# A change to a kernel

A Trainium2 kernel in Tile. Each change is traced through the code before it is run; then its result is given, and at the end why.

## The inputs

From the reference program:

~~~python
D_MODEL = 2048
BATCH = 1
SEQ = 512
DEPTH = 1
EPS = 1e-6
GM_HEADS = 8
GM_HEAD_DIM = 128
GM_W = GM_HEADS * GM_HEAD_DIM
GM_CHUNK = 128
ML_HEADS = 4
ML_QK_DIM = 128
ML_V_DIM = 256
ML_QK_W = ML_HEADS * ML_QK_DIM
ML_W = ML_HEADS * ML_V_DIM
ML_CHUNK = 128
ML_CONV = 4
MIX_W = GM_W + ML_W
SPLITS = [GM_W, GM_W, ML_QK_W, ML_QK_W, ML_W, ML_W, ML_HEADS, ML_HEADS]
PROJ_W = sum(SPLITS)
PEER_HEADS = 8
PEER_QDIM = 128
PEER_HALF = PEER_QDIM // 2
N_KEYS = 128
N_EXPERTS = N_KEYS * N_KEYS
PEER_TOPK = 16
PEER_TOKENS = 128
kernel_name = "hymba_gmlp_mlstm_peer_layer"
_drawn_inputs = setup_inputs
def setup_inputs(seed: int = 0) -> dict:
    key = jax.random.key(seed)
    ks = jax.random.split(key, 24)
    f32 = jnp.float32
    nrm = lambda k, shp, s: jax.random.normal(k, shp, f32) * s
    gain = lambda k, n: 1.0 + 0.02 * jax.random.normal(k, (n,), f32)
    tri = jnp.tril(jnp.ones((GM_CHUNK, GM_CHUNK), f32))
    return {
        "x": jax.random.normal(ks[0], (BATCH, SEQ, D_MODEL), f32),
        "norm1_g": gain(ks[1], D_MODEL),
        "w_in": nrm(ks[2], (D_MODEL, PROJ_W), D_MODEL ** -0.5),
        "gm_vnorm_g": gain(ks[3], GM_W),
        "w_spatial": nrm(ks[4], (GM_HEADS, GM_CHUNK, GM_CHUNK), 0.5 * GM_CHUNK ** -0.5) * tri,
        "b_spatial": 1.0 + 0.01 * jax.random.normal(ks[5], (GM_HEADS, GM_CHUNK), f32),
        "ml_conv_w": nrm(ks[6], (ML_CONV, 2 * ML_QK_W), ML_CONV ** -0.5),
        "ml_conv_b": nrm(ks[7], (2 * ML_QK_W,), 0.01),
        "ml_b_i": nrm(ks[8], (ML_HEADS,), 0.1),
        "ml_b_f": jnp.linspace(3.0, 6.0, ML_HEADS, dtype=f32) + nrm(ks[9], (ML_HEADS,), 0.1),
        "gm_out_g": gain(ks[10], GM_W),
        "ml_out_g": gain(ks[11], ML_W),
        "w_out": nrm(ks[12], (MIX_W, D_MODEL), MIX_W ** -0.5),
        "norm2_g": gain(ks[13], D_MODEL),
        "peer_wq": nrm(ks[14], (D_MODEL, PEER_HEADS * PEER_QDIM), D_MODEL ** -0.5),
        "peer_k1": nrm(ks[15], (PEER_HEADS, N_KEYS, PEER_HALF), PEER_HALF ** -0.5),
        "peer_k2": nrm(ks[16], (PEER_HEADS, N_KEYS, PEER_HALF), PEER_HALF ** -0.5),
        "peer_u": nrm(ks[17], (N_EXPERTS, D_MODEL), D_MODEL ** -0.5),
        "peer_v": nrm(ks[18], (N_EXPERTS, D_MODEL), (PEER_HEADS * PEER_TOPK) ** -0.5),
        "final_g": gain(ks[19], D_MODEL),
    }
def setup_inputs(seed=0):
    import zlib
    import numpy as np
    out = dict(_drawn_inputs(seed))
    spreads = {}
    factors = {'gm_vnorm_g': 64.0,
     'b_spatial': 64.0,
     'ml_conv_b': 8.0,
     'ml_b_i': 64.0,
     'gm_out_g': 19.48,
     'ml_out_g': 18.525,
     'norm2_g': 32.398,
     'final_g': 8.401}
    for name, (base, spread) in spreads.items():
        noise = np.random.default_rng([zlib.crc32(name.encode()), seed]).standard_normal(out[name].shape)
        drawn = base * np.exp(spread * noise) if base else spread * noise
        out[name] = __import__('jax').numpy.asarray(drawn.astype(out[name].dtype))
    for name, factor in factors.items():
        out[name] = (out[name] * factor).astype(out[name].dtype)
    return out
~~~

## The kernel

This version passes the check below.

~~~python
from contextlib import ExitStack
import concourse.bass as bass
import concourse.tile as tile
from concourse import mybir
from concourse._compat import with_exitstack
from concourse.masks import make_identity
F32 = mybir.dt.float32
F32R = mybir.dt.float32r
I32 = mybir.dt.int32
U32 = mybir.dt.uint32
AF = mybir.ActivationFunctionType
ALU = mybir.AluOpType
AX = mybir.AxisListType
PSUM = bass.MemoryType.PSUM
P = 128
T = 512
NT = T // P
D = 2048
KD = D // P
EPS = 1e-6
GH = 8
MH = 4
MV = 256
NP = 8
KP = KD // NP
TOPK = 16
NEG = -3.0e38
BIG = 1.0e30
KSCALE = float(P) ** -0.5
@with_exitstack
def layer(ctx, tc, a, out, dbg=None):
    nc = tc.nc
    dbg = dbg or {}
    def row_bc(src, n):
        return bass.AP(tensor=src.tensor, offset=src.offset, ap=[[0, P], [1, n]])
    def pool(stack, name, bufs=1, side="left"):
        return stack.enter_context(tc.tile_pool(name=name, bufs=bufs, side=side, reuse_waits="tile"))
    keep = pool(ctx, "keep")
    tiny = pool(ctx, "tiny", 4)
    wstack = ExitStack()
    W = {"pool": pool(wstack, "wpool"), "raw": 4, "part": 2}
    ps = ctx.enter_context(tc.tile_pool(name="ps", bufs=4, space=PSUM))
    def bank(tag, name):
        return ps.tile([P, 512], F32, tag=tag, name=name)
    def rstd(dst, ssq, n):
        m = ssq.shape[-1]
        v = tiny.tile([P, 32], F32, tag="rs_v", name="rs_v")[:, :m]
        r = tiny.tile([P, 32], F32, tag="rs_r", name="rs_r")[:, :m]
        t = tiny.tile([P, 32], F32, tag="rs_t", name="rs_t")[:, :m]
        nc.vector.tensor_scalar(v, ssq, 1.0 / n, EPS, op0=ALU.mult, op1=ALU.add)
        nc.scalar.activation(r, v, AF.Sqrt)
        nc.vector.reciprocal(r, r)
        nc.vector.tensor_tensor(t, r, r, op=ALU.mult)
        nc.vector.tensor_tensor(t, t, v, op=ALU.mult)
        nc.vector.tensor_scalar(t, t, -0.5, 1.5, op0=ALU.mult, op1=ALU.add)
        nc.vector.tensor_tensor(dst, r, t, op=ALU.mult)
    def split(src, hi, lo):
        nc.scalar.activation(hi, src, AF.Copy)
        nc.vector.tensor_tensor(lo, src, hi.bitcast(F32), op=ALU.subtract)
    def weight_piece(src, w=KP * 512):
        raw = W["pool"].tile([P, KP * 512], F32, tag="raw", name="raw", bufs=W["raw"])[:, :w]
        hi = W["pool"].tile([P, KP * 512], F32R, tag="whi", name="whi", bufs=W["part"])[:, :w]
        lo = W["pool"].tile([P, KP * 512], F32R, tag="wlo", name="wlo", bufs=W["part"])[:, :w]
        if len(src.shape) == 3:
            j = src.shape[1]
            raw, hi, lo = [z.rearrange("p (j d) -> p j d", j=j) for z in (raw, hi, lo)]
        nc.sync.dma_start(raw, src)
        split(raw, hi, lo)
        return hi, lo
    def mm3(o, sh, sl, mh, ml, start, stop):
        nc.tensor.matmul(o, sh, mh, start=start, stop=False)
        nc.tensor.matmul(o, sh, ml, start=False, stop=False)
        return nc.tensor.matmul(o, sl, mh, start=False, stop=stop)
    ident = keep.tile([P, P], F32, name="ident")
    make_identity(nc, ident)
    zero = keep.tile([P, P], F32, name="zero")
    nc.vector.memset(zero, 0.0)
    tri = keep.tile([P, P], F32, name="tri")
    nc.gpsimd.affine_select(out=tri, in_=zero, pattern=[[1, P]], compare_op=ALU.is_ge,
                            fill=BIG, base=0, channel_multiplier=-1)
    th_stack, xs_stack = ExitStack(), ExitStack()
    tp = pool(th_stack, "tp", side="right")
    Th = tp.tile([P, KD, T], F32R, name="Th")
    Tl = tp.tile([P, KD, T], F32R, name="Tl")
    xp = pool(xs_stack, "xp", side="right")
    with ExitStack() as fx:
        fp = pool(fx, "front", side="right")
        f2 = pool(fx, "front2", 2, side="right")
        g1 = fp.tile([P, KD], F32, name="g1")
        nc.gpsimd.dma_start(g1, a["g1"])
        small = {}
        for n in ("gm_b", "conv_w", "conv_b", "b_if", "g_out", "wsT"):
            small[n] = fp.tile(list(a[n].shape), F32, name=n)
        nc.gpsimd.dma_start(small["b_if"], a["b_if"])
        pg = bank("sm", "pg")
        for j in range(8):
            if j % 4 == 0:
                hi, lo = weight_piece(a["w_gate"][j // 4])
            xr = W["pool"].tile([P, 2, T], F32, tag="raw", name="raw", bufs=W["raw"])
            nc.sync.dma_start(xr, a["xT"][:, 2 * j:2 * j + 2, :])
            for q in range(2):
                k = 2 * j + q
                nc.scalar.activation(Th[:, k, :], xr[:, q, :], AF.Copy, scale=g1[:, k:k + 1])
                nc.vector.scalar_tensor_tensor(Tl[:, k, :], xr[:, q, :], g1[:, k:k + 1], Th[:, k, :].bitcast(F32),
                                               op0=ALU.mult, op1=ALU.subtract)
                c = slice((k % 8) * P, (k % 8 + 1) * P)
                mm3(pg, hi[:, c], lo[:, c], Th[:, k, :], Tl[:, k, :], k == 0, k == KD - 1)
        sq1 = fp.tile([P, NT], F32, name="sq1")
        for t2 in range(2):
            xn = fp.tile([P, 2, D], F32, tag="hm", name="xn")
            nc.scalar.dma_start(xn, a["x"][t2 * 256:(t2 + 1) * 256, :].rearrange("(j p) d -> p j d", p=P))
            for t in range(2):
                nc.scalar.activation(xn[:, t, :], xn[:, t, :], AF.Square,
                                     accum_out=sq1[:, 2 * t2 + t:2 * t2 + t + 1])
        for n in ("gm_b", "conv_w", "conv_b", "g_out", "wsT"):
            nc.gpsimd.dma_start(small[n], a[n])
        gv = fp.tile([P, 1024], F32, name="gv")
        nc.gpsimd.dma_start(gv, row_bc(a["gm_v"], 1024))
        wsT = small["wsT"]
        nc.gpsimd.affine_select(out=wsT, in_=wsT, pattern=[[0, GH], [1, P]], compare_op=ALU.is_ge,
                                fill=0.0, base=0, channel_multiplier=-1)
        r1 = fp.tile([P, NT], F32, name="r1")
        rstd(r1, sq1, D)
        pr = bank("sm", "pr")
        for t in range(NT):
            nc.tensor.matmul(pr[:, t * P:(t + 1) * P], r1[:, t:t + 1].to_broadcast([P, P]), ident,
                             start=True, stop=True)
        rbc = fp.tile([P, T], F32, name="rbc")
        nc.vector.tensor_copy(rbc, pr)
        b_if = small["b_if"]
        rows = fp.tile([4, 8, T], F32, tag="vg", name="rows")
        ig, xf, e, u, ln, t1, b, msk = [rows[:, n, :] for n in range(8)]
        M = fp.tile([4, T], F32, name="M")
        ai = fp.tile([4, T], F32, name="ai")
        nc.vector.tensor_tensor(ig, pg[0:4, :], rbc[0:4, :], op=ALU.mult)
        nc.vector.tensor_scalar(ig, ig, b_if[:, 0:1], None, op0=ALU.add)
        nc.vector.tensor_tensor(xf, pg[32:36, :], rbc[32:36, :], op=ALU.mult)
        nc.vector.tensor_scalar(xf, xf, b_if[:, 1:2], None, op0=ALU.add)
        nc.scalar.activation(e, xf, AF.Abs)
        nc.scalar.activation(e, e, AF.Exp, scale=-1.0)
        nc.vector.tensor_scalar(u, e, 1.0, None, op0=ALU.add)
        nc.scalar.activation(ln, u, AF.Ln)
        nc.vector.tensor_scalar(t1, u, 1.0, None, op0=ALU.subtract)
        nc.vector.tensor_tensor(t1, e, t1, op=ALU.subtract)
        nc.vector.reciprocal(u, u)
        nc.vector.tensor_tensor(t1, t1, u, op=ALU.mult)
        nc.vector.tensor_tensor(ln, ln, t1, op=ALU.add)
        nc.vector.tensor_scalar(xf, xf, -1.0, 0.0, op0=ALU.mult, op1=ALU.max)
        lf = xf
        nc.vector.tensor_tensor(lf, xf, ln, op=ALU.add)
        nc.vector.tensor_scalar(lf, lf, -1.0, None, op0=ALU.mult)
        nc.vector.memset(msk, 1.0)
        for c in range(NT):
            nc.vector.memset(msk[:, c * P:c * P + 1], 0.0)
        nc.vector.tensor_tensor_scan(b, msk, lf, initial=0.0, op0=ALU.mult, op1=ALU.add)
        aa = ig
        nc.vector.tensor_tensor(aa, ig, b, op=ALU.subtract)
        mp = fp.tile([4, NT + 1], F32, name="mp")
        nc.vector.memset(mp[:, 0:1], 0.0)
        for c in range(NT):
            s = slice(c * P, (c + 1) * P)
            nc.vector.tensor_tensor_scan(M[:, s], aa[:, s], aa[:, s], initial=mp[:, c:c + 1],
                                         op0=ALU.max, op1=ALU.max)
            l = (c + 1) * P - 1
            nc.vector.tensor_tensor(mp[:, c + 1:c + 2], b[:, l:l + 1], M[:, l:l + 1], op=ALU.add)
            nc.scalar.activation(ai[:, s], M[:, s], AF.Exp, scale=-1.0, bias=mp[:, c:c + 1])
        mt = b
        nc.vector.tensor_tensor(mt, b, M, op=ALU.add)
        pc = bank("sm", "pc")
        for c in range(NT):
            for n, src in enumerate((aa, mt)):
                o = (2 * c + n) * 4
                nc.tensor.matmul(pc[:, o:o + 4], src[:, c * P:(c + 1) * P], ident[0:4, 0:4],
                                 start=True, stop=True)
        cols = fp.tile([P, NT, 2, 4], F32, name="cols")
        nc.vector.tensor_copy(cols.rearrange("p a b c -> p (a b c)"), pc[:, 0:32])
        floor = fp.tile([P, NT, 4], F32, name="floor")
        nc.scalar.activation(floor, cols[:, :, 1, :], AF.Exp, scale=-1.0)
        qk = xp.tile([P, 8, T], F32, tag="sA", name="qk")
        for ch in range(2):
            pq = [bank("mm", f"pq{ch}_{i}") for i in range(4)]
            for j in range(NP):
                hi, lo = weight_piece(a["w_in"][ch, j])
                for i in range(4):
                    for q in range(KP):
                        k = KP * j + q
                        c = slice(q * 512 + i * P, q * 512 + (i + 1) * P)
                        mm3(pq[i], hi[:, c], lo[:, c], Th[:, k, :], Tl[:, k, :], k == 0, k == KD - 1)
            for i in range(4):
                ct = 4 * ch + i
                pre = f2.tile([P, 3 + T], F32, tag="pre", name="pre")
                nc.vector.memset(pre[:, 0:3], 0.0)
                nc.vector.tensor_tensor(pre[:, 3:], pq[i], rbc, op=ALU.mult)
                cv = f2.tile([P, T], F32, tag="cv", name="cv")
                w = small["conv_w"]
                nc.vector.tensor_scalar(cv, pre[:, 0:T], w[:, ct, 0:1], None, op0=ALU.mult)
                for j in range(1, 4):
                    nc.vector.scalar_tensor_tensor(cv, pre[:, j:j + T], w[:, ct, j:j + 1], cv,
                                                   op0=ALU.mult, op1=ALU.add)
                nc.scalar.activation(qk[:, ct, :], cv, AF.Silu, bias=small["conv_b"][:, ct:ct + 1])
                if ch == 1:
                    nc.vector.tensor_scalar(qk[:, ct, :], qk[:, ct, :], KSCALE, None, op0=ALU.mult)
        def project(ch, evac):
            pn = [bank("mm", f"pn{ch}_{t}") for t in range(NT)]
            for j in range(NP):
                hi, lo = weight_piece(a["w_in"][ch, j])
                for t in range(NT):
                    for q in range(KP):
                        k = KP * j + q
                        c = slice(q * 512, (q + 1) * 512)
                        s = slice(t * P, (t + 1) * P)
                        mm3(pn[t], Th[:, k, s], Tl[:, k, s], hi[:, c], lo[:, c], k == 0, k == KD - 1)
            for t in range(NT):
                evac(t, pn[t])
        mv = xp.tile([P, NT, MH, MV + 1], F32, tag="sB", name="mv")
        for t in range(NT):
            nc.vector.memset(mv[:, t, :, MV:MV + 1], 1.0)
        for hf in range(2):
            def ev(t, p, hf=hf):
                nc.vector.tensor_scalar(mv[:, t, 2 * hf:2 * hf + 2, 0:MV], p.rearrange("p (h v) -> p h v", h=2),
                                        r1[:, t:t + 1], None, op0=ALU.mult)
            project(2 + hf, ev)
        hm = fp.tile([P, NT, 1024], F32, tag="hm", name="hm")
        Cs = fp.tile([P, MH, MV + 1], F32, name="Cs")
        for c in range(NT):
            s = slice(c * P, (c + 1) * P)
            l = P - 1
            mb = bank("sm", f"mb{c}")
            ab = bank("sm", f"ab{c}")
            for h in range(MH):
                sel = ident[0:4, h:h + 1].to_broadcast([4, P])
                nc.tensor.matmul(mb[:, h * P:(h + 1) * P], sel, M[:, s], start=True, stop=True)
                nc.tensor.matmul(ab[:, h * P:(h + 1) * P], sel, ai[:, s], start=True, stop=True)
            mbv = mb.rearrange("p (h t) -> p h t", h=MH)
            abv = ab.rearrange("p (h t) -> p h t", h=MH)
            E = f2.tile([P, MH, P], F32, tag="E", name="E")
            for h in range(MH):
                nc.vector.scalar_tensor_tensor(E[:, h, :], mbv[:, h, :], cols[:, c, 0, h:h + 1], tri,
                                               op0=ALU.subtract, op1=ALU.max)
            nc.scalar.activation(E, E, AF.Exp, scale=-1.0)
            if c > 0:
                qa = f2.tile([P, MH, P], F32, tag="qa", name="qa")
                nc.vector.tensor_tensor(qa, qk[:, 0:4, s], abv, op=ALU.mult)
                ac = f2.tile([P, MH], F32, tag="ac", name="ac")
                nc.vector.tensor_copy(ac, abv[:, :, l])
            pS = bank("sm", f"pS{c}")
            for h in range(MH):
                nc.tensor.matmul(pS[:, h * P:(h + 1) * P], qk[:, 4 + h, s], qk[:, h, s], start=True, stop=True)
            sT = f2.tile([P, MH, P], F32, tag="sT", name="sT")
            nc.vector.tensor_tensor(sT, pS.rearrange("p (h t) -> p h t", h=MH), E, op=ALU.mult)
            if c < NT - 1:
                pk = bank("sm", f"pk{c}")
                for h in range(MH):
                    nc.tensor.transpose(pk[:, h * P:(h + 1) * P], qk[:, 4 + h, s], ident)
                kw = f2.tile([P, MH, P], F32, tag="kw", name="kw")
                for h in range(MH):
                    nc.vector.tensor_scalar(kw[:, h, :], pk[:, h * P:(h + 1) * P], E[:, h, l:l + 1], None,
                                            op0=ALU.mult)
            for h in range(MH):
                pn = bank("sm", f"pn{c}_{h}")[:, 0:MV + 1]
                nc.tensor.matmul(pn, sT[:, h, :], mv[:, c, h, :], start=True, stop=c == 0)
                if c > 0:
                    nc.tensor.matmul(pn, qa[:, h, :], Cs[:, h, :], start=False, stop=True)
                dn = tiny.tile([P, 2], F32, tag="dn", name="dn")
                nc.vector.tensor_copy(dn[:, 0:1], pn[:, MV:MV + 1])
                nc.vector.scalar_tensor_tensor(dn[:, 1:2], dn[:, 0:1], -1.0, floor[:, c, h:h + 1],
                                               op0=ALU.mult, op1=ALU.max)
                nc.vector.tensor_tensor(dn[:, 0:1], dn[:, 0:1], dn[:, 1:2], op=ALU.max)
                nc.vector.reciprocal(dn[:, 1:2], dn[:, 0:1])
                nc.vector.tensor_scalar(hm[:, c, h * MV:(h + 1) * MV], pn[:, 0:MV], dn[:, 1:2], None, op0=ALU.mult)
                if c < NT - 1:
                    pC = bank("sm", f"pC{c}_{h}")[:, 0:MV + 1]
                    nc.tensor.matmul(pC, kw[:, h, :], mv[:, c, h, :], start=True, stop=True)
                    if c == 0:
                        nc.scalar.activation(Cs[:, h, :], pC, AF.Copy)
                    else:
                        nc.vector.scalar_tensor_tensor(Cs[:, h, :], Cs[:, h, :], ac[:, h:h + 1], pC,
                                                       op0=ALU.mult, op1=ALU.add)
        vg = fp.tile([P, NT, 1024], F32, tag="vg", name="vg")
        sqv = fp.tile([P, NT, 2], F32, name="sqv")
        for hf in range(2):
            def ev(t, p, hf=hf):
                o = vg[:, t, hf * 512:(hf + 1) * 512]
                nc.scalar.activation(o, p, AF.Gelu_apprx_tanh, scale=r1[:, t:t + 1])
                nc.scalar.activation(f2.tile([P, T], F32, tag="cv", name="cv"), o, AF.Square, accum_out=sqv[:, t, hf:hf + 1])
            project(4 + hf, ev)
        sv1 = fp.tile([P, NT], F32, name="sv1")
        nc.vector.tensor_tensor(sv1, sqv[:, :, 0], sqv[:, :, 1], op=ALU.add)
        rv = fp.tile([P, NT], F32, name="rv")
        rstd(rv, sv1, 1024)
        for t in range(NT):
            nc.vector.scalar_tensor_tensor(vg[:, t, :], vg[:, t, :], rv[:, t:t + 1], gv, op0=ALU.mult, op1=ALU.mult)
        for h in range(GH):
            px = bank("sm", f"px{h}")
            d = slice(h * P, (h + 1) * P)
            for t in range(NT):
                nc.tensor.matmul(px[:, t * P:(t + 1) * P], wsT[:, h, :], vg[:, t, d], start=True, stop=True)
            nc.vector.tensor_scalar(vg[:, :, d], px.rearrange("p (t d) -> p t d", t=NT),
                                    small["gm_b"][:, h:h + 1], None, op0=ALU.add)
        def head_norm(y, hf, nh, nm):
            w = 512 // nh
            o = hf * 512
            sq = fp.tile([P, NT, nh], F32, name=f"sq_{nm}{hf}")
            for t in range(NT):
                for h in range(nh):
                    nc.scalar.activation(f2.tile([P, T], F32, tag="cv", name="cv")[:, 0:w],
                                         y[:, t, o + h * w:o + (h + 1) * w], AF.Square, accum_out=sq[:, t, h:h + 1])
            rr = fp.tile([P, NT, nh], F32, name=f"rr_{nm}{hf}")
            rstd(rr.rearrange("p a b -> p (a b)"), sq.rearrange("p a b -> p (a b)"), w)
            for h in range(nh):
                for t in range(NT):
                    v = y[:, t, o + h * w:o + (h + 1) * w]
                    nc.vector.tensor_scalar(v, v, rr[:, t, h:h + 1], None, op0=ALU.mult)
        for hf in range(2):
            def ev(t, p, hf=hf):
                o = vg[:, t, hf * 512:(hf + 1) * 512]
                uu = f2.tile([P, 512], F32, tag="cv", name="cv")
                nc.scalar.activation(uu, p, AF.Gelu_apprx_tanh, scale=r1[:, t:t + 1])
                nc.vector.tensor_tensor(o, o, uu, op=ALU.mult)
            project(6 + hf, ev)
            head_norm(vg, hf, 4, "gm")
        for hf in range(2):
            def ev(t, p, hf=hf):
                o = hm[:, t, hf * 512:(hf + 1) * 512]
                uu = f2.tile([P, 512], F32, tag="cv", name="cv")
                nc.scalar.activation(uu, p, AF.Sigmoid, scale=r1[:, t:t + 1])
                nc.vector.tensor_tensor(o, o, uu, op=ALU.mult)
            project(8 + hf, ev)
            head_norm(hm, hf, 2, "ml")
        for k in range(KD):
            y = (vg, hm)[k // 8]
            d = slice((k % 8) * P, (k % 8 + 1) * P)
            py = bank("sm", f"py{k}")
            for t in range(NT):
                nc.tensor.transpose(py[:, t * P:(t + 1) * P], y[:, t, d], ident)
            go = small["g_out"][:, k:k + 1]
            nc.scalar.activation(Th[:, k, :], py, AF.Copy, scale=go)
            nc.vector.scalar_tensor_tensor(Tl[:, k, :], py, go, Th[:, k, :].bitcast(F32),
                                           op0=ALU.mult, op1=ALU.subtract)
        xa = xp.tile([P, 2, D], F32, tag="sA", name="xa")
        xb = xp.tile([P, 2, D], F32, tag="sB", name="xb")
        xs = [xa[:, 0, :], xa[:, 1, :], xb[:, 0, :], xb[:, 1, :]]
        sq2 = keep.tile([P, NT, 4], F32, name="sq2")
        for t in range(NT):
            nc.gpsimd.dma_start(xs[t], a["x"][t * P:(t + 1) * P, :])
        for ch in range(4):
            po = [bank("mm", f"po{ch}_{t}") for t in range(NT)]
            for j in range(NP):
                hi, lo = weight_piece(a["w_out"][ch, j])
                for t in range(NT):
                    for q in range(KP):
                        k = KP * j + q
                        c = slice(q * 512, (q + 1) * 512)
                        s = slice(t * P, (t + 1) * P)
                        mm3(po[t], Th[:, k, s], Tl[:, k, s], hi[:, c], lo[:, c], k == 0, k == KD - 1)
            for t in range(NT):
                o = xs[t][:, ch * 512:(ch + 1) * 512]
                nc.vector.tensor_tensor(o, po[t], o, op=ALU.add)
                nc.scalar.activation(f2.tile([P, T], F32, tag="cv", name="cv"), o, AF.Square,
                                     accum_out=sq2[:, t, ch:ch + 1])
        if "x2" in dbg:
            for t in range(NT):
                nc.sync.dma_start(dbg["x2"][t * P:(t + 1) * P, :], xs[t])
    eidx = keep.tile([P, P], I32, name="eidx")
    gate0 = keep.tile([P, P], F32, name="gate0")
    x2d = [tc.dram_tile([P, D], F32, name=f"x2d{t}") for t in range(NT)]
    h2d = tc.dram_tile([P, D], F32, name="h2d")
    with ExitStack() as mx:
        mid = pool(mx, "mid", side="right")
        g2c = mid.tile([P, KD], F32, name="g2c")
        nc.gpsimd.dma_start(g2c, a["g2c"])
        ss2 = mid.tile([P, NT], F32, name="ss2")
        r2 = mid.tile([P, NT], F32, name="r2")
        nc.vector.tensor_reduce(ss2, sq2, axis=AX.X, op=ALU.add)
        rstd(r2, ss2, D)
        for t in range(NT):
            dg = mid.tile([P, P], F32, name="dg", bufs=2)
            nc.vector.tensor_scalar(dg, ident, r2[:, t:t + 1], None, op0=ALU.mult)
            for kb in range(4):
                pt = bank("sm", f"pt{t}_{kb}")
                s = slice(t * P, (t + 1) * P)
                for q in range(4):
                    k = 4 * kb + q
                    z = pt[:, q * P:(q + 1) * P]
                    nc.tensor.matmul(z, xs[t][:, k * P:(k + 1) * P], dg, start=True, stop=True)
                    nc.scalar.activation(Th[:, k, s], z, AF.Copy, scale=g2c[:, k:k + 1])
                    nc.vector.scalar_tensor_tensor(Tl[:, k, s], z, g2c[:, k:k + 1], Th[:, k, s].bitcast(F32),
                                                   op0=ALU.mult, op1=ALU.subtract)
        g2 = mid.tile([P, D], F32, name="g2")
        nc.gpsimd.dma_start(g2, row_bc(a["g2"], D))
        hn = mid.tile([P, D], F32, name="hn")
        nc.vector.scalar_tensor_tensor(hn, xs[0], r2[:, 0:1], g2, op0=ALU.mult, op1=ALU.mult)
        nc.gpsimd.dma_start(h2d, hn)
        for t in range(NT):
            nc.gpsimd.dma_start(x2d[t], xs[t])
    xs_stack.close()
    rstack = ExitStack()
    rp = pool(rstack, "route", side="right")
    kk = rp.tile([P, 8, 256], F32, name="kk")
    nc.gpsimd.dma_start(kk, a["kk"])
    io16 = rp.tile([P, 16], F32, name="io16")
    nc.gpsimd.iota(io16, pattern=[[1, 16]], base=0, channel_multiplier=0, allow_small_or_imprecise_dtypes=True)
    qp = rp.tile([P, 8, T], F32, name="qp")
    for ch in range(2):
        pq = [bank("mm", f"pw{ch}_{i}") for i in range(4)]
        for j in range(NP):
            hi, lo = weight_piece(a["wq"][ch, j])
            for i in range(4):
                for q in range(KP):
                    k = KP * j + q
                    c = slice(q * 512 + i * P, q * 512 + (i + 1) * P)
                    mm3(pq[i], hi[:, c], lo[:, c], Th[:, k, :], Tl[:, k, :], k == 0, k == KD - 1)
        for i in range(4):
            nc.scalar.activation(qp[:, 4 * ch + i, :], pq[i], AF.Copy)
    wstack.close()
    W["pool"] = pool(ctx, "wpool2")
    W["raw"], W["part"] = 3, 4
    gstack = ExitStack()
    gp = pool(gstack, "gp")
    h20 = gp.tile([P, D], F32, name="h20")
    nc.gpsimd.dma_start(h20, h2d)
    sels = [gp.tile([P, 3, P], F32, name=f"sels{t}") for t in range(NT)]
    def top16(src, vals, idx):
        nc.vector.max(out=vals[:, 0:8], in_=src)
        nc.vector.max_index(out=idx[:, 0:8], in_max=vals[:, 0:8], in_values=src)
        nc.vector.match_replace(out=src, in_to_replace=vals[:, 0:8], in_values=src, imm_value=NEG)
        nc.vector.max(out=vals[:, 8:16], in_=src)
        nc.vector.max_index(out=idx[:, 8:16], in_max=vals[:, 8:16], in_values=src)
    def route(t):
        s = slice(t * P, (t + 1) * P)
        sc = rp.tile([P, 16, P], F32, name="sc")
        val = rp.tile([P, 16, TOPK], F32, name="val")
        ind = rp.tile([P, 16, TOPK], U32, name="ind")
        sv = rp.tile([P, 8, TOPK], F32, name="sv")
        pos = rp.tile([P, 8, TOPK], U32, name="pos")
        for hb in range(4):
            pz = bank("sm", f"pz{t}_{hb}")
            for q in range(2):
                h = 2 * hb + q
                nc.tensor.matmul(pz[:, q * 256:(q + 1) * 256], qp[:, h, s], kk[:, h, :], start=True, stop=True)
            nc.scalar.activation(sc[:, 4 * hb:4 * hb + 4, :], pz.rearrange("p (l n) -> p l n", l=4), AF.Copy)
            for l in range(4 * hb, 4 * hb + 4):
                top16(sc[:, l, :], val[:, l, :], ind[:, l, :])
                if l % 2:
                    yield
            for h in (2 * hb, 2 * hb + 1):
                cand = rp.tile([P, TOPK, TOPK], F32, name="cand")
                nc.vector.tensor_tensor(cand, val[:, 2 * h, :, None].to_broadcast([P, TOPK, TOPK]),
                                        val[:, 2 * h + 1, None, :].to_broadcast([P, TOPK, TOPK]), op=ALU.add)
                top16(cand.rearrange("p a b -> p (a b)"), sv[:, h, :], pos[:, h, :])
                yield
        inf = rp.tile([P, 16, TOPK], F32, name="inf")
        nc.vector.tensor_copy(inf, ind)
        for n in range(2):
            ru = rp.tile([P, 8, TOPK], U32, name="ru")
            if n == 0:
                nc.vector.tensor_scalar(ru, pos, 4, None, op0=ALU.logical_shift_right)
            else:
                nc.vector.tensor_scalar(ru, pos, 15, None, op0=ALU.bitwise_and)
            rf = rp.tile([P, 8 * TOPK], F32, name="rf")
            nc.vector.tensor_copy(rf, ru.rearrange("p a b -> p (a b)"))
            for h in range(8):
                oh = rp.tile([P, TOPK, TOPK], F32, name="oh")
                r = slice(h * TOPK, (h + 1) * TOPK)
                nc.vector.tensor_tensor(oh, rf[:, r, None].to_broadcast([P, TOPK, TOPK]),
                                        io16[:, None, :].to_broadcast([P, TOPK, TOPK]), op=ALU.is_equal)
                nc.vector.tensor_tensor(oh, oh, inf[:, 2 * h + n, None, :].to_broadcast([P, TOPK, TOPK]),
                                        op=ALU.mult)
                nc.vector.tensor_reduce(sels[t][:, n, r], oh, axis=AX.X, op=ALU.add)
                if h % 2:
                    yield
        g3 = sels[t][:, 2, :].rearrange("p (h k) -> p h k", h=8)
        nc.vector.tensor_tensor(g3, sv, sv[:, :, 0:1].to_broadcast([P, 8, TOPK]), op=ALU.subtract)
        nc.scalar.activation(g3, g3, AF.Exp)
        gs = rp.tile([P, 8], F32, name="gs")
        nc.vector.tensor_reduce(gs, g3, axis=AX.X, op=ALU.add)
        nc.vector.reciprocal(gs, gs)
        nc.vector.tensor_tensor(g3, g3, gs[:, :, None].to_broadcast([P, 8, TOPK]), op=ALU.mult)
        if t == 0:
            ef = rp.tile([P, P], F32, name="ef")
            nc.vector.scalar_tensor_tensor(ef, sels[t][:, 0, :], float(P), sels[t][:, 1, :],
                                           op0=ALU.mult, op1=ALU.add)
            nc.vector.tensor_copy(eidx, ef)
        yield
    NB = (T - P) // 32
    Wd = [tc.dram_tile([P, P, 32], F32, name=f"Wd{n}") for n in range(NB)]
    def combine():
        for t in range(1, NT):
            yield from route(t)
        rstack.close()
        with ExitStack() as wx:
            wp = pool(wx, "wp", side="right")
            io = wp.tile([P, P], F32, name="io")
            nc.gpsimd.iota(io, pattern=[[1, P]], base=0, channel_multiplier=0, allow_small_or_imprecise_dtypes=True)
            for t in range(1, NT):
                pt = bank("sm", f"pst{t}")
                for n in range(3):
                    nc.tensor.transpose(pt[:, n * P:(n + 1) * P], sels[t][:, n, :], ident)
                sT = wp.tile([P, 3, P], F32, name="selT", bufs=2)
                nc.scalar.activation(sT, pt[:, 0:384].rearrange("p (n t) -> p n t", n=3), AF.Copy)
                for blk in range(4):
                    wst = wp.tile([P, P, 32], F32, name="wst", bufs=2)
                    for f in range(8):
                        pw = bank("sm", f"pwb{t}_{blk}_{f}")
                        for i in range(4):
                            c = blk * 32 + f * 4 + i
                            o1 = wp.tile([P, P], F32, name="o1", bufs=4)
                            o2 = wp.tile([P, P], F32, name="o2", bufs=4)
                            nc.vector.tensor_scalar(o1, io, sT[:, 0, c:c + 1], sT[:, 2, c:c + 1],
                                                    op0=ALU.is_equal, op1=ALU.mult)
                            nc.vector.tensor_scalar(o2, io, sT[:, 1, c:c + 1], None, op0=ALU.is_equal)
                            nc.tensor.matmul(pw[:, i * P:(i + 1) * P], o2, o1, start=True, stop=True)
                        nc.scalar.activation(wst[:, :, f * 4:f * 4 + 4].rearrange("p i t -> p t i"),
                                             pw.rearrange("p (t i) -> p t i", t=4), AF.Copy)
                        yield
                    nc.gpsimd.dma_start(Wd[(t - 1) * 4 + blk], wst)
    act = gp.tile([P, P], F32, name="act")
    pace = []
    LAG = 4
    def fetch(src, table, q):
        g = src.tile([P, D], F32, tag="g", name="g", bufs=3)
        i = nc.gpsimd.indirect_dma_start(out=g, out_offset=None, in_=table,
                                         in_offset=bass.IndirectOffsetOnAxis(ap=eidx[:, q:q + 1], axis=0))
        if len(pace) > LAG:
            tc.add_manual_dep(i.ins, pace[-1 - LAG].name, mybir.DependencyInfo(
                mybir.DependencyClass.Sync, mybir.DependencyReason.DATA), reason="pace")
        return g
    def dots():
        for q in range(P):
            g = fetch(gp, a["peer_u"], q)
            nc.vector.tensor_tensor_reduce(out=Th[:, :, 0:P], in0=h20.rearrange("p (k t) -> p k t", k=KD),
                                           in1=g.rearrange("p (k t) -> p k t", k=KD), op0=ALU.mult, op1=ALU.add,
                                           scale=1.0, scalar=0.0, accum_out=act[:, q:q + 1])
            yield
    def advance(g, n):
        for _ in range(n):
            if next(g, 0) == 0:
                return False
        return True
    NE = P
    GE = 8
    NG = NE // GE
    TD = T - P
    Ad = [tc.dram_tile([P, GE, TD], F32, name=f"Ad{g}") for g in range(NG)]
    first, second, comb = route(0), dots(), combine()
    LA = 3
    NPC = 2 * NE
    cpstack = ExitStack()
    C, At, Wt = [], [], []
    def product(g):
        A, c, w = At[g % len(At)], C[g % len(C)], Wt[0]
        nc.scalar.dma_start(A, Ad[g])
        for n in range(NB):
            nc.scalar.dma_start(w[:, n], Wd[n][:, g * GE:(g + 1) * GE, :])
        for j in range(0, GE, 2):
            s = slice(j, j + 2)
            av = A[:, s].rearrange("p j (b t) -> p j b t", t=32)
            nc.vector.tensor_tensor(av, av, w[:, :, s].rearrange("p b j t -> p j b t"), op=ALU.mult)
            split(A[:, s], c[:, 0, s], c[:, 1, s])
            yield
    def v_piece(n):
        g, ch, pc = n // (4 * (GE // 2)), n // (GE // 2) % 4, n % (GE // 2)
        r = (g * GE + 2 * pc) * P
        return weight_piece(a["peer_v"][r:r + 2 * P, ch * 512:(ch + 1) * 512].rearrange("(j p) d -> p j d", p=P))
    queue = [weight_piece(a["u"][n]) for n in range(LA)]
    started = 0
    owed = 0.0
    owed_c = 0.0
    begun = None
    for n in range(NPC):
        e, hf = n // 2, n % 2
        if n + LA < NPC:
            queue.append(weight_piece(a["u"][n + LA]))
        else:
            queue.append(v_piece(n + LA - NPC))
        if n % 4 == 0:
            ast = gp.tile([P, 2, TD], F32, name="ast", bufs=2)
        if hf == 0:
            pu = bank("mm", f"pu{e}")[:, 0:TD]
        hi, lo = queue.pop(0)
        for q in range(8):
            k = 8 * hf + q
            c = slice(q * P, (q + 1) * P)
            last = mm3(pu, hi[:, c], lo[:, c], Th[:, k, P:], Tl[:, k, P:], k == 0, k == KD - 1)
        pace.append(last.ins)
        if hf == 1:
            nc.scalar.activation(ast[:, e % 2, :], pu, AF.Gelu_apprx_tanh)
            if e % 2 == 1:
                o = e % GE - 1
                nc.scalar.dma_start(Ad[e // GE][:, o:o + 2, :], ast)
        if not started:
            if not advance(first, 1):
                started = n + 1
        else:
            owed += P / float(NPC - started)
            while owed >= 1:
                owed -= 1
                advance(second, 1)
            owed_c += 212.0 / (NPC - 16 - started)
            while owed_c >= 1:
                owed_c -= 1
                if not advance(comb, 1) and begun is None:
                    cp = pool(cpstack, "cp", side="right")
                    At.append(cp.tile([P, GE, TD], F32, name="At0"))
                    Wt.append(cp.tile([P, NB, GE, 32], F32, name="Wt0"))
                    C.append(cp.tile([P, 2, GE, TD], F32R, name="C0"))
                    begun = product(0)
            if begun is not None:
                advance(begun, 1)
    assert begun is not None
    advance(second, P)
    advance(begun, GE)
    nc.scalar.activation(gate0, act, AF.Gelu_apprx_tanh)
    nc.vector.tensor_tensor(gate0, gate0, sels[0][:, 2, :], op=ALU.mult)
    gstack.close()
    vp = pool(ctx, "vp")
    At.append(vp.tile([P, GE, TD], F32, name="At1"))
    C.append(tp.tile([P, 2, GE, TD], F32R, tag="Tl", name="C1"))
    acc = tp.tile([P, NT, D], F32, tag="Th", name="acc")
    for t in range(NT):
        nc.gpsimd.dma_start(acc[:, t, :], x2d[t])
    def sums():
        for q in range(P):
            g = fetch(vp, a["peer_v"], q)
            nc.vector.scalar_tensor_tensor(acc[:, 0, :], g, gate0[:, q:q + 1], acc[:, 0, :],
                                           op0=ALU.mult, op1=ALU.add)
            yield
    third = sums()
    nv = NG * 4 * (GE // 2)
    n = 0
    for g in range(NG):
        c = C[g % 2]
        nxt = product(g + 1) if g + 1 < NG else iter(())
        for ch in range(4):
            po = [bank(("mm", "sm")[ch % 2], f"pv{g}_{ch}_{t}") for t in range(3)]
            for pc in range(GE // 2):
                if n + LA < nv:
                    queue.append(v_piece(n + LA))
                hi, lo = queue.pop(0)
                for t in range(3):
                    s = slice(t * P, (t + 1) * P)
                    for j in range(2):
                        e = 2 * pc + j
                        last = mm3(po[t], c[:, 0, e, s], c[:, 1, e, s], hi[:, j], lo[:, j], e == 0, e == GE - 1)
                pace.append(last.ins)
                n += 1
                if n % 2:
                    advance(third, 1)
                if ch > 0:
                    advance(nxt, 1)
            for t in range(3):
                o = acc[:, t + 1, ch * 512:(ch + 1) * 512]
                nc.vector.tensor_tensor(o, po[t], o, op=ALU.add)
    advance(third, P)
    fg = vp.tile([P, D], F32, tag="At1", name="fg")
    nc.gpsimd.dma_start(fg, row_bc(a["final_g"], D))
    for t in range(NT):
        y = vp.tile([P, D], F32, tag="g", name="y", bufs=3)
        fs = tiny.tile([P, 2], F32, tag="fs", name="fs")
        nc.scalar.activation(y, acc[:, t, :], AF.Square, accum_out=fs[:, 0:1])
        rstd(fs[:, 1:2], fs[:, 0:1], D)
        nc.vector.scalar_tensor_tensor(y, acc[:, t, :], fs[:, 1:2], fg, op0=ALU.mult, op1=ALU.mult)
        nc.sync.dma_start(out[t * P:(t + 1) * P, :], y)
    cpstack.close()
    th_stack.close()
def prepare(i):
    import numpy as np
    A = {n: np.asarray(v) for n, v in i.items()}
    x = A["x"][0]
    w = A["w_in"]
    def cols(m, lo, hi):
        n = (hi - lo) // 512
        return m[:, lo:hi].reshape(NP, KP, P, n, 512).transpose(3, 0, 2, 1, 4).reshape(n, NP, P, KP * 512)
    wg = np.zeros((D, P), np.float32)
    wg[:, 0:4] = w[:, 5120:5124]
    wg[:, 32:36] = w[:, 5124:5128]
    kk = np.zeros((P, 8, 256), np.float32)
    kk[0:64, :, 0:128] = A["peer_k1"].transpose(2, 0, 1)
    kk[64:128, :, 128:256] = A["peer_k2"].transpose(2, 0, 1)
    o = {
        "xT": x.T.reshape(KD, P, T).transpose(1, 0, 2),
        "x": x,
        "g1": A["norm1_g"].reshape(KD, P).T,
        "w_gate": wg.reshape(2, 8, P, P).transpose(0, 2, 1, 3).reshape(2, P, 1024),
        "w_in": np.concatenate([cols(w, 2048, 4096), cols(w, 1024, 2048), cols(w, 0, 1024), cols(w, 4096, 5120)]),
        "gm_v": A["gm_vnorm_g"],
        "wsT": A["w_spatial"].transpose(2, 0, 1),
        "gm_b": A["b_spatial"].T,
        "conv_w": A["ml_conv_w"].reshape(4, 8, P).transpose(2, 1, 0),
        "conv_b": A["ml_conv_b"].reshape(8, P).T,
        "b_if": np.stack([A["ml_b_i"], A["ml_b_f"]], 1),
        "g_out": np.concatenate([A["gm_out_g"], A["ml_out_g"]]).reshape(KD, P).T,
        "w_out": cols(A["w_out"], 0, D),
        "g2": A["norm2_g"],
        "g2c": A["norm2_g"].reshape(KD, P).T,
        "wq": cols(A["peer_wq"], 0, 1024),
        "kk": kk,
        "u": A["peer_u"].reshape(P, P, 2, 8, P).transpose(0, 2, 4, 3, 1).reshape(2 * P, P, 1024),
        "peer_u": A["peer_u"],
        "peer_v": A["peer_v"],
        "final_g": A["final_g"],
    }
    return {n: np.ascontiguousarray(v) for n, v in o.items()}
def kernel(**inputs):
    import numpy as np
    import concourse.bacc as bacc
    from concourse.bass_utils import run_bass_kernel_spmd as run
    nc = bacc.Bacc("TRN2", target_bir_lowering=False, num_devices=1)
    arrays, args = {}, {}
    for name, v in prepare(inputs).items():
        arrays[f"in_{name}"] = v
        args[name] = nc.dram_tensor(f"in_{name}", v.shape, mybir.dt.from_np(v.dtype), kind="ExternalInput").ap()
    out = nc.dram_tensor("out_0", (T, D), F32, kind="ExternalOutput").ap()
    with tile.TileContext(nc, schedule_with_timeline_sim=True) as tc:
        layer(tc, args, out)
    r = run(nc, [arrays], core_ids=[0])
    return np.asarray(r.results[0]["out_0"]).reshape(1, T, D)
~~~

## The check

Each version is built for the chip and then run in the instruction-level simulator with its race detector on. The run must end, and the outputs must be finite and agree with the reference within bounds. A version can fail by a data race, a semaphore race, a deadlock, NaN or inf, wrong values, a read of memory that it has not written, or a refusal by the build. The simulator fills memory that was never written with NaN and refuses most reads of bytes that still belong to an earlier tile. Tile gives a tile its slot at its first write; tiles of one tag take their slots in the order in which the code first writes them, while other ready work may be reordered; a deadlock over slots is found when the kernel is built.

## Change 1, to the kernel above

~~~diff
--- before.py
+++ after.py
@@ -6,6 +6,7 @@
 from concourse.masks import make_identity
 F32 = mybir.dt.float32
 F32R = mybir.dt.float32r
+BF16 = mybir.dt.bfloat16
 I32 = mybir.dt.int32
 U32 = mybir.dt.uint32
 AF = mybir.ActivationFunctionType
@@ -87,7 +88,7 @@
         fp = pool(fx, "front", side="right")
         f2 = pool(fx, "front2", 2, side="right")
         g1 = fp.tile([P, KD], F32, name="g1")
-        nc.gpsimd.dma_start(g1, a["g1"])
+        nc.sync.dma_start(g1, a["g1"])
         small = {}
         for n in ("gm_b", "conv_w", "conv_b", "b_if", "g_out", "wsT"):
             small[n] = fp.tile(list(a[n].shape), F32, name=n)
@@ -108,8 +109,8 @@
         sq1 = fp.tile([P, NT], F32, name="sq1")
         for t2 in range(2):
             xn = fp.tile([P, 2, D], F32, tag="hm", name="xn")
-            nc.scalar.dma_start(xn, a["x"][t2 * 256:(t2 + 1) * 256, :].rearrange("(j p) d -> p j d", p=P))
             for t in range(2):
+                nc.sync.dma_start(xn[:, t, :], a["x"][(2 * t2 + t) * P:(2 * t2 + t + 1) * P, :])
                 nc.scalar.activation(xn[:, t, :], xn[:, t, :], AF.Square,
                                      accum_out=sq1[:, 2 * t2 + t:2 * t2 + t + 1])
         for n in ("gm_b", "conv_w", "conv_b", "g_out", "wsT"):
@@ -483,14 +484,14 @@
             nc.vector.tensor_copy(eidx, ef)
         yield
     NB = (T - P) // 32
-    Wd = [tc.dram_tile([P, P, 32], F32, name=f"Wd{n}") for n in range(NB)]
+    Wd = tc.dram_tile([NB, P, P, 32], F32, name="Wd")
     def combine():
         for t in range(1, NT):
             yield from route(t)
         rstack.close()
         with ExitStack() as wx:
             wp = pool(wx, "wp", side="right")
-            io = wp.tile([P, P], F32, name="io")
+            io = wp.tile([P, P], BF16, name="io")
             nc.gpsimd.iota(io, pattern=[[1, P]], base=0, channel_multiplier=0, allow_small_or_imprecise_dtypes=True)
             for t in range(1, NT):
                 pt = bank("sm", f"pst{t}")
@@ -498,18 +499,26 @@
                     nc.tensor.transpose(pt[:, n * P:(n + 1) * P], sels[t][:, n, :], ident)
                 sT = wp.tile([P, 3, P], F32, name="selT", bufs=2)
                 nc.scalar.activation(sT, pt[:, 0:384].rearrange("p (n t) -> p n t", n=3), AF.Copy)
+                gb = wp.tile([P, P], BF16, name="gb")
+                gf = wp.tile([P, 3, P], F32, name="gf", bufs=2)
+                for n in range(3):
+                    nc.vector.tensor_copy(gb, sT[:, 2, :])
+                    nc.vector.tensor_copy(gf[:, n, :], gb)
+                    if n < 2:
+                        nc.vector.tensor_tensor(sT[:, 2, :], sT[:, 2, :], gf[:, n, :], op=ALU.subtract)
                 for blk in range(4):
                     wst = wp.tile([P, P, 32], F32, name="wst", bufs=2)
                     for f in range(8):
                         pw = bank("sm", f"pwb{t}_{blk}_{f}")
                         for i in range(4):
                             c = blk * 32 + f * 4 + i
-                            o1 = wp.tile([P, P], F32, name="o1", bufs=4)
-                            o2 = wp.tile([P, P], F32, name="o2", bufs=4)
-                            nc.vector.tensor_scalar(o1, io, sT[:, 0, c:c + 1], sT[:, 2, c:c + 1],
-                                                    op0=ALU.is_equal, op1=ALU.mult)
+                            o2 = wp.tile([P, P], BF16, name="o2", bufs=4)
                             nc.vector.tensor_scalar(o2, io, sT[:, 1, c:c + 1], None, op0=ALU.is_equal)
-                            nc.tensor.matmul(pw[:, i * P:(i + 1) * P], o2, o1, start=True, stop=True)
+                            for n in range(3):
+                                o1 = wp.tile([P, P], BF16, name="o1", bufs=8)
+                                nc.vector.tensor_scalar(o1, io, sT[:, 0, c:c + 1], gf[:, n, c:c + 1],
+                                                        op0=ALU.is_equal, op1=ALU.mult)
+                                nc.tensor.matmul(pw[:, i * P:(i + 1) * P], o2, o1, start=n == 0, stop=n == 2)
                         nc.scalar.activation(wst[:, :, f * 4:f * 4 + 4].rearrange("p i t -> p t i"),
                                              pw.rearrange("p (t i) -> p t i", t=4), AF.Copy)
                         yield
@@ -549,9 +558,10 @@
     C, At, Wt = [], [], []
     def product(g):
         A, c, w = At[g % len(At)], C[g % len(C)], Wt[0]
-        nc.scalar.dma_start(A, Ad[g])
-        for n in range(NB):
-            nc.scalar.dma_start(w[:, n], Wd[n][:, g * GE:(g + 1) * GE, :])
+        nc.sync.dma_start(A, Ad[g])
+        yield
+        nc.sync.dma_start(w, Wd[:, :, g * GE:(g + 1) * GE, :].rearrange("b p i t -> p b i t"))
+        yield
         for j in range(0, GE, 2):
             s = slice(j, j + 2)
             av = A[:, s].rearrange("p j (b t) -> p j b t", t=32)
@@ -609,7 +619,7 @@
                 advance(begun, 1)
     assert begun is not None
     advance(second, P)
-    advance(begun, GE)
+    advance(begun, GE + 2)
     nc.scalar.activation(gate0, act, AF.Gelu_apprx_tanh)
     nc.vector.tensor_tensor(gate0, gate0, sels[0][:, 2, :], op=ALU.mult)
     gstack.close()
@@ -625,6 +635,11 @@
             nc.vector.scalar_tensor_tensor(acc[:, 0, :], g, gate0[:, q:q + 1], acc[:, 0, :],
                                            op0=ALU.mult, op1=ALU.add)
             yield
+    fg = vp.tile([P, D], F32, name="fg")
+    nc.gpsimd.dma_start(fg, row_bc(a["final_g"], D))
+    sq3 = vp.tile([P, 3, 4], F32, name="sq3")
+    ss3 = vp.tile([P, 4], F32, name="ss3")
+    r3 = vp.tile([P, 4], F32, name="r3")
     third = sums()
     nv = NG * 4 * (GE // 2)
     n = 0
@@ -644,23 +659,37 @@
                         last = mm3(po[t], c[:, 0, e, s], c[:, 1, e, s], hi[:, j], lo[:, j], e == 0, e == GE - 1)
                 pace.append(last.ins)
                 n += 1
-                if n % 2:
-                    advance(third, 1)
-                if ch > 0:
-                    advance(nxt, 1)
+                if n % 15 != 0:
+                    owed += P / (nv * 14 / 15.0 - 32)
+                    while owed >= 1:
+                        owed -= 1
+                        advance(third, 1)
+                advance(nxt, 1)
             for t in range(3):
                 o = acc[:, t + 1, ch * 512:(ch + 1) * 512]
                 nc.vector.tensor_tensor(o, po[t], o, op=ALU.add)
-    advance(third, P)
-    fg = vp.tile([P, D], F32, tag="At1", name="fg")
-    nc.gpsimd.dma_start(fg, row_bc(a["final_g"], D))
-    for t in range(NT):
-        y = vp.tile([P, D], F32, tag="g", name="y", bufs=3)
-        fs = tiny.tile([P, 2], F32, tag="fs", name="fs")
-        nc.scalar.activation(y, acc[:, t, :], AF.Square, accum_out=fs[:, 0:1])
-        rstd(fs[:, 1:2], fs[:, 0:1], D)
-        nc.vector.scalar_tensor_tensor(y, acc[:, t, :], fs[:, 1:2], fg, op0=ALU.mult, op1=ALU.mult)
-        nc.sync.dma_start(out[t * P:(t + 1) * P, :], y)
+                if g == NG - 1:
+                    nc.scalar.activation(vp.tile([P, 512], F32, name="sj", bufs=2), o, AF.Square,
+                                         accum_out=sq3[:, t, ch:ch + 1])
+                    nc.vector.tensor_tensor(o, o, fg[:, ch * 512:(ch + 1) * 512], op=ALU.mult)
+        if g == NG - 2:
+            advance(third, P)
+            y = vp.tile([P, D], F32, tag="g", name="y", bufs=3)
+            nc.scalar.activation(y, acc[:, 0, :], AF.Square, accum_out=ss3[:, 3:4])
+            rstd(r3[:, 3:4], ss3[:, 3:4], D)
+            nc.vector.scalar_tensor_tensor(y, acc[:, 0, :], r3[:, 3:4], fg, op0=ALU.mult, op1=ALU.mult)
+            nc.sync.dma_start(out[0:P, :], y)
+    nc.vector.tensor_reduce(ss3[:, 0:3], sq3, axis=AX.X, op=ALU.add)
+    rstd(r3[:, 0:3], ss3[:, 0:3], D)
+    for t in range(3):
+        for hf in range(2):
+            s = slice(hf * 1024, (hf + 1) * 1024)
+            o = acc[:, t + 1, s]
+            if hf:
+                nc.scalar.activation(o, o, AF.Copy, scale=r3[:, t:t + 1])
+            else:
+                nc.vector.tensor_scalar(o, o, r3[:, t:t + 1], None, op0=ALU.mult)
+            nc.sync.dma_start(out[(t + 1) * P:(t + 2) * P, s], o)
     cpstack.close()
     th_stack.close()
 def prepare(i):
~~~

### Trace

1. Hunks in order.
- `BF16` is a new constant.
- `g1` and the `xn` loads move to the sync queue. `xn` now loads 128 rows per DMA into the same "hm" slot.
- `Wd` becomes one DRAM tile [12,128,128,32].
- `io`, `o1` and `o2` become BF16. `gb` and `gf` are new in `wp`. Each column of `pw` now takes three matmuls.
- `product` uses sync, two DMAs and two more yields; the drain becomes `GE + 2`.
- `vp` gains `fg` (own slot), `sq3`, `ss3`, `r3` and `sj`; tiny's `fs` goes.
- The pacing of `third` and `nxt` changes. The final norm is split, with token tile 0 finished at `g == NG - 2`.

2. `g1` and `xn`. For t2=1, t=1 the source is rows 384:512, destination `xn[:, 1, :]`, and the square goes to `sq1[:, 3:4]`. Old row `t2*256 + j*128 + p` is the same row. Both `xn` tiles share "hm", and Tile waits on the tile's readers. Nothing changes numerically.

3. `Wd`. The writer is `nc.gpsimd.dma_start(Wd[(t - 1) * 4 + blk], wst)`, indices 0 to 11, each [128,128,32]. The reader takes `Wd[:, :, g*8:g*8+8, :]` as p,b,i,t = [128,12,8,32], matching `w`. Runs are 256 floats and partitions come from dim 0 of `w`. Does any read precede its write? `product(0)` is created only after `comb` is exhausted, so all twelve writes are traced before it and become dependencies.

4. Gate split. Is the BF16 route exact enough? `gb` rounds the gate, `gf[:, n]` holds the rounded value in fp32, and the rest is subtracted for n=0,1. Three bf16 parts hold about 24 bits. `io` holds 0..127, exact in bf16. `o1` is 0 or an already rounded bf16 value, `o2` is 0 or 1. Both matmul operands are bf16 and the output is fp32, so there is no low-precision accumulation. Both pointer scalars of `o1` are fp32, as the engine's shared dtype requires.

5. PSUM bank `pw`. For i=0 the flags are start at n=0 and stop at n=2, then i=1 starts in the same bank. The Trainium skill says a first matmul clears the written-bits of the whole bank. Group i=0 is finished by then, and the bits of i=1 are clear, so n=1 and n=2 of i=1 add onto their own n=0. The last group i=3 is the same. Groups never overlap in time on TensorE's ordered matmuls, so sums are right.

6. Slots in `wp`. Each `o1` has one reader, the matmul right after it, and eight slots. `gb` has one slot, written and read on VectorE three times per t. `sT[:, 2, :]` is no longer read in the inner loop. No cycle is seen.

7. `product` count. The yields are 1 + 1 + 4 = 6, then the end. In the second phase `advance(nxt, 1)` runs 16 times per g, more than 7. `w` has one slot; the reload for g+1 follows product g's four multiplies, which finished being issued in the previous g. `A` alternates between At0 and At1. Each sync DMA waits only on earlier work whose weight loads precede it in program order. For `product(0)`, the Wd stores sit on the gpsimd queue behind gathers paced on a matmul more than four pieces back, whose loads were issued long before. This closes the deadlock question.

8. Pacing of `third`. nv = 16*4*4 = 256; the increment is 128/(238.9-32) = 0.619. 128 gathers need about 207 counted steps, near n=222, inside g=13. At g=14 (n=240) `advance(third, P)` finishes any remainder before `acc[:, 0, :]` is squared. The order is correct.

9. Final norm. At g=15 the last addition into `o` is followed by Square into `sq3[:, t, ch]`, then `o * fg`. All twelve `sq3` columns are written (t 0..2, ch 0..3) before the reduce. `r3[:, 0:3]` is written before use. The output rows (t+1)*128 cover 128..511, and token tile 0 covers the rest. Values hold.

10. Space in `wp`, during combine: io 256, selT 3072, gb 256, gf 3072, wst 32768, o1 2048, o2 1024 = 42496. With tp 65536, keep 2624, tiny 1664, wpool2 45056 and gp 45568 the total is 202944. It fits.

11. Space in the last phase. `vp` is live together with `cp`, since `cpstack.close()` comes at the end.
- tp: Th 32768 + Tl 32768 (acc is 4*2048*4 = 32768, C1 24576) = 65536.
- cp: At0 8*384*4 = 12288, Wt0 12*8*32*4 = 12288, C0 24576; sum 49152.
- keep: ident, zero, tri, eidx, gate0 at 512, sq2 64; sum 2624.
- tiny, 4 slots: three of 128 and `dn` padded to 32; 1664 (`fs` is gone).
- wpool2: (3 + 4 + 4)*4096 = 45056.
- vp: At1 12288, g 3*8192 = 24576, fg 8192, sj 2*2048 = 4096, sq3 64, ss3 32, r3 32; sum 49280.
Total: 65536 + 49152 + 2624 + 1664 + 45056 + 49280 = 213312 bytes.

12. Is that over? The Trainium skill's SBUF page gives 224 KiB less a 16 KiB descriptor scratch, about 208 KiB = 212992. The total exceeds it by 320 bytes. Without any padding to 32 bytes tiny is 1568 and vp 49232, total 213168, still 176 over. The earlier version had vp 36864 and tiny 1792, total 201024 here.

13. Could the true limit be higher? The passing front phase adds up as keep 2624, tiny 1792, wpool 32768, tp 65536, xp 32832, front 52352, front2 24704 = 212608, which is 384 under 212992. That agrees with a 208 KiB limit, though it does not prove it is exact.

14. Weighing. The values, banks and orderings close. The one fault is `fg` in its own 8192-byte slot plus `sj`, where `fg` formerly reused "At1". With `cp` still open, the left and right pools together exceed the partition by 320 bytes. This would stop the build on every schedule. The remaining doubt is the "about" in the limit. The forecast is a refusal for lack of space.

Verdict before the run: the build refuses it (chance of passing: 27 in 100).

### Result

The version was refused by the build.

~~~text
ValueError: Not enough space for pool "vp" with 48.125 kb per partition, max_allocated=0 in MemoryType.SB. There was 47.65625 kb per partition left
  Pool allocated at kernel.py:38
  line 744, in kernel: layer(tc, args, out)
~~~

## Trying a fix

Steps 11 to 14 found this fault: 48.125 kb is the trace's 49280 bytes for `vp`, and 47.65625 kb is 48800, so 480 bytes are lacking, not 320. A repair must free that much; one `sj` slot frees 2048, and nothing reads `sj`, whereas `fg` must stay beside "At1".

~~~diff
--- before.py
+++ after.py
@@ -670,5 +670,5 @@
                 nc.vector.tensor_tensor(o, po[t], o, op=ALU.add)
                 if g == NG - 1:
-                    nc.scalar.activation(vp.tile([P, 512], F32, name="sj", bufs=2), o, AF.Square,
+                    nc.scalar.activation(vp.tile([P, 512], F32, name="sj", bufs=1), o, AF.Square,
                                          accum_out=sq3[:, t, ch:ch + 1])
                     nc.vector.tensor_tensor(o, o, fg[:, ch * 512:(ch + 1) * 512], op=ALU.mult)
~~~

`vp` falls to 47232 bytes against 48800 left, a margin of 1568. Each new `sj` waits only for the preceding Square, an earlier instruction of the same engine, so one slot closes no cycle. The refusal may have hidden a fault in what had not yet been simulated: the three-matmul groups that share `pw`, or the sync-queue loads in `product`. In both, Tile keeps conflicting accesses in program order, so a pass is likely. Chance of passing: 83 in 100.

The patched version passed the check.

The run confirms that `vp` now fits and that what the build refusal hid passes the check; the patched version was not run on a chip. The patch cures the fault: it frees more than the 480 bytes that were lacking. "`fg` must stay beside "At1"" is false: its load could move behind `product(15)`, the last user of At1, and share that slot, which no run tested.

## Why change 1 failed

The pools open at one time must together fit one partition, a rule that the message's wording carries. Before the change `vp` held only At1 and three `g` slots: `fg` was loaded after the last product and reused the slot of tag "At1", and no `sj` existed. That kept the sum far enough below the limit although `cp` was still open.

On a chip. The build refuses this version, so no program exists and nothing reaches a chip.

The trace in hindsight. The forecast was right, and steps 11 and 12 decided it.

Step 14: "exceed the partition by 320 bytes" is false. Step 12 is right that the total exceeds 212992 by 320, but the build left these pools less than that. The other pools listed in step 11 sum to 164032, so the space left implies 212832 for all the pools, 160 below 212992. What takes those 160 bytes is not shown. The front phase of step 13, 212608, still fits.

Step 5: "the bits of i=1 are clear, so" gives a false reason for a true result; n=1 and n=2 add because n=0 of i=1 has set those bits, and clear bits would make them overwrite.

Step 7: "more than four pieces back" is false; `pace[-1 - LAG]` with `LAG = 4` is four behind the newest.

The remaining doubt, the "about" in 208 KiB, is settled against this version. The failing run did not test the values and orderings of steps 2 to 9; the patched version leaves those lines as they were, apart from the `sj` slot, and its pass agrees with their results.

To carry over. When a change gives a pool more or larger slots, as when a tile no longer shares a tag or a new scratch tile is added, add up in bytes every pool open at the same time, padding included. When the sum lies within a few hundred bytes of 208 KiB, do not treat that limit as exact.
